# A change to a kernel

A Trainium2 kernel in raw Bass. Each change is traced through the code before it is run; then its result is given, and at the end why.

## The inputs

From the reference program:

~~~python
D_MODEL = 1024
BATCH = 1
SEQ = 512
DEPTH = 1
GRID_W = 64
CTX_LEN = 256
N_MIXERS = 4
EPS = 1e-6
N_MOD = 6
FNET_GROUPS = 4
FNET_GROUP_DIM = D_MODEL // FNET_GROUPS
NA_HEADS = 16
NA_HEAD_DIM = D_MODEL // NA_HEADS
NA_WIN_ROWS = 8
NA_WIN_COLS = 16
SG_CHUNK = 128
SG_GROUPS = 4
SG_DIM = D_MODEL
SG_GROUP_DIM = SG_DIM // SG_GROUPS
ATT_HEADS = 16
ATT_KV_HEADS = 4
ATT_GROUP = ATT_HEADS // ATT_KV_HEADS
ATT_HEAD_DIM = D_MODEL // ATT_HEADS
ATT_Q_BLOCK = 128
ROPE_THETA = 10000.0
FFN_DIM = 2816
FFN_CONV = 3
CONV_WIDTH = D_MODEL
CONV_K = 3
RET_HEADS = 4
RET_QK_DIM = D_MODEL // RET_HEADS
RET_V_DIM = 2 * RET_QK_DIM
RET_QK = RET_HEADS * RET_QK_DIM
RET_V = RET_HEADS * RET_V_DIM
CHUNK = 128
ROPE_BASE = 10000.0
D_FF = -(-8 * D_MODEL // (3 * 256)) * 256
IN_SIZES = (CONV_WIDTH, CONV_WIDTH, CONV_WIDTH, RET_QK, RET_QK, RET_V, RET_V, D_MODEL, D_MODEL)
N_IN = sum(IN_SIZES)
_drawn_inputs = setup_inputs
def setup_inputs(seed=0):
    out = dict(first_inputs(seed))
    for name, value in second_inputs(seed + 1).items():
        if name != "x":
            out[name + "_2"] = value
    return out
def setup_inputs(seed=0):
    import zlib
    import numpy as np
    out = dict(_drawn_inputs(seed))
    spreads = {}
    factors = {'b_mod': 3.503,
     'g_norm_mix': 8.0,
     'g_norm_ffn': 6.199,
     'b_ffn_conv': 21.598,
     'g_ret_2': 3.775}
    for name, (base, spread) in spreads.items():
        noise = np.random.default_rng([zlib.crc32(name.encode()), seed]).standard_normal(out[name].shape)
        drawn = base * np.exp(spread * noise) if base else spread * noise
        out[name] = jnp.asarray(drawn.astype(out[name].dtype))
    for name, factor in factors.items():
        out[name] = (out[name] * factor).astype(out[name].dtype)
    return out
~~~

## The kernel

This version passes the check below. Parts that the changes do not touch are left out, as marked.

~~~python
from contextlib import ExitStack
import numpy as np
import concourse.bass as bass
from concourse import mybir
P = 128
D = 1024
T = 512
KT = D // P
TT = T // P
FF = 2816
FT = FF // P
GROUP = 256
# ... lines 13 to 60 left out
FNET_TILES = [(m, slice(0, T)) for m in range(FNET_FULL)] + [(m, t_) for t_ in HALVES for m in range(FNET_FULL, KT)]
FNET_HALF = KT - FNET_FULL
FNET_RING = 6
FNET_BANKS = [2 + n % FNET_RING for n in range(len(FNET_TILES))]
# ... lines 65 to 130 left out
def earlier(p, by=1):
# ... lines 132 to 163 left out
def build(nc, t, out):
# ... lines 165 to 169 left out
    with ctx:
# ... lines 171 to 177 left out
        act_hi, act_lo = sb("act_hi", [P, KT, T], F32R), sb("act_lo", [P, KT, T], F32R)
# ... lines 179 to 202 left out
        ps = ctx.enter_context(nc.psum_tensor("ps", [P, 8, T], F32))
# ... lines 204 to 250 left out
        def t1_of(f, k):
            if f == 2:
                return [w[:, S_T1 + k // 2, HALVES[k % 2]] for w in (wide_hi, wide_lo)]
            return [w[:, k, HALVES[1]] for w in (act_hi, act_lo)]
        def moving(f, form, k):
            if form in T_AT[f]:
                return t_hi[f][:, k, T_AT[f][form], :], t_lo[f][:, k, T_AT[f][form], :]
            if form == F5:
                return t1_of(f, k)
            b, t_ = {F1: (k, HALVES[0]), F5: (k, HALVES[1]), F2: (QUAD + k, HALVES[0]), F3: (QUAD + k, HALVES[1])}[form]
            return act_hi[:, b, t_], act_lo[:, b, t_]
        def product_out(form, o):
            bank, half = {F1: (1, 0), F6: (7, 0), F2: ((4, 2)[o], 0), F3: ((4, 2)[o], 1), F7: ((5, 3)[o], 0), F5: ((5, 3)[o], 1),
                          F4: ((5, 3)[o], 0)}[form]
            return ps[:, bank, HALVES[half]]
        down_t_hi, down_t_lo = [t_view(gates_r, 0), t_view(act_hi, 0)], [t_view(gates_r, 6), t_view(act_lo, 0)]
        def down_sums(k):
            bank = DOWN_T_BANK[k]
            return ps[:, bank:bank + 2, :].rearrange("p s t -> p (s t)")[:, HALF:4 * HALF].rearrange("p (i t) -> p i t", i=3)
        def down_t1(k):
            return tmp[:, k % 4 // 2, HALVES[k % 2]]
        def down_rows(k):
            a = k // QUAD * KT + k % QUAD
            return a, a + QUAD
        def down_moving(form, p, k):
            c = p[2]
            if form in T_AT[0]:
                return down_t_hi[c][:, k, T_AT[0][form], :], down_t_lo[c][:, k, T_AT[0][form], :]
            a, b = down_rows(c * QUAD + k)
            row, t_ = {F1: (a, HALVES[0]), F5: (a, HALVES[1]), F2: (b, HALVES[0]), F3: (b, HALVES[1])}[form]
            return wide_hi[:, row, t_], wide_lo[:, row, t_]
        def down_bank(j):
            return (4, 2)[j % 2]
        def down_out(form, p):
            bank = down_bank(p[1] + 1)
            b, half = {F1: (1, 0), F6: (7, 0), F7: (1, 1), F5: (7, 1), F2: (bank, 0), F3: (bank, 1), F4: (bank + 1, 0)}[form]
            return ps[:, b, HALVES[half]]
        def sum6_psum(p):
            return ps[:, 0 if is_first(p) else 6, :]
        def gained_psum(m):
            return ps[:, 4 + m % 4, :]
        square_psum = ps[:, 1, :]
        def gate_psum(o):
            return ps[:, (4, 2)[o], :]
        def value_psum(o):
            return ps[:, (5, 3)[o], :]
        def raw_pair(p):
            slot = unit_slot(p[0] - 3, unit_of(p)) if p[0] >= 3 else (SEVEN[p[0]] + PAIR * p[2]) % RAW
            return [raw[:, slot + s, :] for s in range(PAIR)]
        def raw_pair_loaded(engine, p, s):
            f, e, o = p
            if f >= 3:
                engine.wait_ge(raw_loaded[unit_slot(f - 3, unit_of(p)) + s], unit_loads(f - 3, unit_of(p)))
                return
            slot = (SEVEN[f] + PAIR * o) % RAW + s
            if f == 0:
                engine.wait_ge(raw_loaded[slot], FNET_LOADS + 16 + 16 * e)
            else:
                engine.wait_ge(raw_loaded[slot], FNET_LOADS + LOADS[0 if f == 2 else 1] + 16 + 16 * (SEVEN[f] // RAW + e + o))
        def col(name, i=0):
            return cols[:, ds(i + AT[name] - EARLY, 1)]
        def early_cols(name, i, n):
            return early[:, AT[name] + i:AT[name] + i + n]
        def late_cols(name, n):
            return cols[:, AT[name] - EARLY:AT[name] - EARLY + n]
        def dft_rows(k):
            return raw[:, k // 2, k % 2 * T:(k % 2 + 1) * T]
        def u_tile(m):
            return tmp[:, 5 + m, :] if m < 2 else u_bank(m)
        def u_bank(m):
            return ps[:, 2 + m % U_BANKS, :]
        def f_even(m):
            return ps[:, F_BANK[m % 3], :]
        def f_odd(m):
            return ps[:, F_BANK[m % 3] + 1, :]
        def f_sine(m):
            return tmp[:, 0, (m % 2) * HALF:(m % 2 + 1) * HALF]
        def f_tile(m):
            return tmp[:, 1 + m % 3, :]
        def f32(ap):
            return ap.bitcast(F32)
        def gate_free_at(p):
            return number(p) * 2 + 1 if p[0] == 1 else number(p) * 3 + 3
        def mod_done(c, m):
            if c == 0:
                return KT + m + 1 - SHIFT_POOL
            q = MOD_ORDER.index(c)
# ... lines 338 to 344 stand in the diff
            return w[:, s0:s0 + 2, :].rearrange("p s t -> p (s t)")
        def fnet_weights(m):
            if m < SPLIT:
                return w_hi[:, m, :], w_lo[:, m, :]
            return flat(wide_hi, 2 * (m - SPLIT)), flat(wide_lo, 2 * (m - SPLIT))
        def first_weights(p):
            if p < SPLIT:
                return w_hi[:, p, :], w_lo[:, p, :]
            return flat(wide_hi, S_FIRST + 2 * (p - SPLIT)), flat(wide_lo, S_FIRST + 2 * (p - SPLIT))
        def fnet_slot(m):
            return (m + RAW - 1) % RAW
        x_loaded = [sem(f"x_loaded{i}") for i in range(TT)]
        dft_loaded = [sem(f"dft_loaded{i}") for i in range(2)]
        early_loaded, dftd_loaded, cols_loaded = (sem(n) for n in ("early_loaded", "dftd_loaded", "cols_loaded"))
        rope_loaded, xt_loaded, rel_loaded = sem("rope_loaded"), sem("xt_loaded"), sem("rel_loaded")
        modw_loaded = [sem(f"modw_loaded{i}") for i in range(MOD_SLOTS)]
        mod_early_loaded = [sem(f"mod_early_loaded{i}") for i in range(MOD_SLOTS)]
        fnet_hi_made, fnet_split = sem("fnet_hi_made"), sem("fnet_split")
        raw_loaded = [sem(f"raw_loaded{i}") for i in range(RAW)]
        dft_hi_made, dftd_hi_made, dft_split = sem("dft_hi_made"), sem("dftd_hi_made"), sem("dft_split")
        hi_made, split_done, panel_used = sem("hi_made"), sem("split_done"), sem("panel_used")
        consts_set = sem("consts_set")
        chain, act_chain = sem("chain"), sem("act_chain")
        silu_c_made, silu_row_made, silu_row_copied = sem("silu_c_made"), sem("silu_row_made"), sem("silu_row_copied")
        x_std, x_rstd = sem("x_std"), sem("x_rstd")
        xr_hi_made, xr_made = sem("xr_hi_made"), sem("xr_made")
        lg_exp = sem("lg_exp")
        mod_step, shift_product, shift_summed = (sem(n) for n in ("mod_step", "shift_product", "shift_summed"))
        res_scaled, keys_done, key_scale_made = sem("res_scaled"), sem("keys_done"), sem("key_scale_made")
        u_done, u_copied, u_hi_made, u_made = (sem(n) for n in ("u_done", "u_copied", "u_hi_made", "u_made"))
        dc_step = sem("dc_step")
        f_done, f_q_copied, f_made, f_hi_made, f_ready = (
            sem(n) for n in ("f_done", "f_q_copied", "f_made", "f_hi_made", "f_ready"))
        fnet_done, fnet_free = sem("fnet_done"), sem("fnet_free")
        res_squared, squares_added, norm_summed, norm_std, norm_rstd = (
            [sem(f"{n}{i}") for i in range(4)]
            for n in ("res_squared", "squares_added", "norm_summed", "norm_std", "norm_rstd"))
        normed, norm_hi_made, act_ready = sem("normed"), *(
            [sem(f"{n}{i}") for i in range(3)] for n in ("norm_hi_made", "act_ready"))
        up_done = sem("up_done")
        conv_step, silu_made, prod_made, prod_hi_made, wide_ready = (
            [sem(f"{n}{f}") for f in range(2)]
            for n in ("conv_step", "silu_made", "prod_made", "prod_hi_made", "wide_ready"))
        part_done = sem("part_done")
        kept_scaled, kept_copied = fnet_hi_made, fnet_split
        kept_loaded, kept_stored = xt_loaded, [early_loaded, dftd_loaded]
        product_done, form_summed, form_hi_made, form_lo_pool = x_loaded
        form_lo_dve, joined, half_copied, gained = mod_early_loaded
        t_summed, t_hi_made = dft_loaded
        t_ready = sem("t_ready")
        dn_done, dn_free = [sem("dn_done0"), sem("dn_done1")], [sem("dn_free0"), sem("dn_free1")]
        mix_done, mix_step, mix_free, mix_hi_made, mix_ready = (
            sem(n) for n in ("mix_done", "mix_step", "mix_free", "mix_hi_made", "mix_ready"))
        gate_done, gate_scaled, gate_free = sem("gate_done"), sem("gate_scaled"), sem("gate_free")
        decay_args, decay_made = sem("decay_args"), sem("decay_made")
        qk_done, rot_step, rot_made, rot_hi_made, rot_ready = (
            sem(n) for n in ("qk_done", "rot_step", "rot_made", "rot_hi_made", "rot_ready"))
        v_done, v_summed, v_mean, v_hi_made, v_ready = (sem(n) for n in ("v_done", "v_summed", "v_mean", "v_hi_made", "v_ready"))
        s_done, s_decayed, s_hi_made, s_ready = (sem(n) for n in ("s_done", "s_decayed", "s_hi_made", "s_ready"))
        mid_done, mid_free, mid_added = sem("mid_done"), sem("mid_free"), sem("mid_added")
        o_done, o_squared, o_added, o_summed, o_std, o_rstd = (
            sem(n) for n in ("o_done", "o_squared", "o_added", "o_summed", "o_std", "o_rstd"))
        gsw_done, gsw_scaled, gsw_silu, o_gated, ret_made, ret_hi_made, ret_ready = (
            sem(n) for n in ("gsw_done", "gsw_scaled", "gsw_silu", "o_gated", "ret_made", "ret_hi_made", "ret_ready"))
        merge_hi_made, merge_ready = sem("merge_hi_made"), sem("merge_ready")
        wo_done, wo_free = sem("wo_done"), sem("wo_free")
        out_gained, out_made, out_made_pool = (
            [sem(f"{n}{i}") for i in range(2)] for n in ("out_gained", "out_made", "out_made_pool"))
        out_stored = sem("out_stored")
        block = ctx.enter_context(nc.Block())
        @block.sync
        def _(sp):
            def view(w, k):
                return w.rearrange("(k p) n -> p k n", k=k)
            w_up = view(t["w_ffn_up"], KT)
            w_in = view(t["w_in_2"], KT)
            w_out_r = t["w_r_out_2"].rearrange("(h k p) n -> p h k n", h=HEADS, k=VT)
            def panel(p, slot, src, blocks):
                if isinstance(p, int) and HEAD0 <= p < HEAD0 + RAW:
                    pair_free(pair_of(2, MIXES - 2 + (p - HEAD0) // PAIR), (p - HEAD0) % PAIR)
# ... lines 425 to 473 left out
            sp.wait_ge(dc_step, DC_DONE)
# ... lines 475 to 633 left out
        def _(pool):
# ... lines 635 to 645 left out
            def fnet_lo(m):
                hi, lo = fnet_weights(m)
# ... lines 648 to 656 left out
            for m in range(KT):
                pool.wait_ge(f_hi_made, m + 1)
                pool.wait_ge(mod_step, mod_done(0, SHIFT_POOL + m // 2))
                nc.gpsimd.tensor_tensor(act_lo[:, m, 1:], f_tile(m)[:, 1:], f32(act_hi[:, m, 1:]), SUB).then_inc(f_ready, 1)
# ... lines 661 to 801 left out
                add5(unit[4])
                std_split(f, 8, 1)
                add7(unit[4])
                forms(4, 5)
                forms(5)
                pool.wait_ge(product_done, counted(PRODUCTS, unit[5], F6))
                std_split(f, 11, 0)
                std_split(f, 11, 1)
            pool_periods(1, FT)
            pool_down(1)
            for i in range(2):
                t_ = slice(i * HALF, (i + 1) * HALF)
                for m in range(OUT_POOL, KT):
                    pool.wait_ge(out_gained[i], m - OUT_POOL + 1)
                    pool.wait_ge(norm_std[3], 2 * i + 2)
                    nc.gpsimd.tensor_tensor(gates[:, m, t_], gates[:, m, t_], tmp[:, 2, t_], MUL).then_inc(out_made_pool[i], 1)
        @block.tensor
        def _(pe):
            mm = nc.tensor.matmul
            def product(o, w, wl, a, al, start, stop, opens=False):
                ins = mm(o, w, a, start=start, stop=False)
                if opens:
                    ins.then_inc(panel_used, 1)
                mm(o, wl, a, start=False, stop=False)
                return mm(o, w, al, start=False, stop=stop)
            def w_block(two, b, n=P):
                hi, lo = two if isinstance(two, tuple) else (w_hi[:, two, :], w_lo[:, two, :])
                return hi[:, b * n:(b + 1) * n], lo[:, b * n:(b + 1) * n]
            def tile(o, p, two, a_hi, a_lo, ready=None, k=KT, part=0, parts=1, again=False, between=None):
                if part == 0 and p is not None:
                    pe.wait_ge(split_done, p + 1)
                opens = p is not None and not (isinstance(p, int) and p == 0) and part == 0 and not again
                for b in range(k):
                    if ready:
                        pe.wait_ge(ready[0], ready[1] + b + 1)
                    ins = product(o, *w_block(two, parts * b + part), a_hi[:, b, :], a_lo[:, b, :], b == 0, b == k - 1,
                                  opens=opens and b == 0)
                    if between and b == between[0]:
                        between[1]()
                return ins
            def dft_tokens(tiles):
                for k in range(TT):
                    if tiles[0] == 0:
                        pe.wait_ge(xr_made, k + 1)
                        pe.wait_ge(dft_split, k + 1)
                    for m in tiles:
                        ins = product(u_bank(m), xr_hi[:, k, m * P:(m + 1) * P], xr_lo[:, k, m * P:(m + 1) * P],
                                      wide_hi[:, S_DFT + k, :], wide_lo[:, S_DFT + k, :], k == 0, k == TT - 1)
                        if k == TT - 1:
                            ins.then_inc(u_done, 1)
            pe.wait_ge(consts_set, 6)
            pe.wait_ge(early_loaded, 16)
            pe.wait_ge(silu_c_made, 1)
            for k in range(KT):
                ins = mm(silu_psum[:, k * P:(k + 1) * P], silu_c[:, k:k + 1].broadcast_to([P, P]), identity, start=True, stop=True)
            ins.then_inc(silu_row_made, 1)
            for k in range(WARM):
                mm(ps[:, 7, 0:P], ones[:, :], identity, start=True, stop=True)
            dft_tokens(range(4))
            dft_tokens([4])
            dft_tokens([5])
            for m in (6, 7):
                pe.wait_ge(u_copied, m - 5)
                dft_tokens([m])
            half = T // 2
            def features(o, m, part, c0, n):
                g, e = m // 2, m % 2
                sl = slice(part * GROUP + e * P, part * GROUP + (e + 1) * P)
                for k in range(2):
                    ins = product(o[:, 0:n], wide_hi[:, S_DFTD + k, sl], wide_lo[:, S_DFTD + k, sl],
                                  wide_hi[:, S_U + 2 * g + k, c0:c0 + n], wide_lo[:, S_U + 2 * g + k, c0:c0 + n],
                                  k == 0, k == 1)
                return ins
            pe.wait_ge(dft_split, TT + 1)
            for m in range(3):
                pe.wait_ge(u_made, 2 * m + 4)
                features(f_odd(m), m, 1, half, half)
            for m in range(3):
                features(f_even(m), m, 0, 0, half + 2).then_inc(f_done, 1)
            for m in range(3, KT):
# ... lines 882 to 895 stand in the diff
                pe.wait_ge(squares_added[0], FNET_FULL - 1 + (FNET_HALF - 1) * (i + 1))
                pe.wait_ge(res_squared[0], n)
                mm(ps[:, bank, halves[i]], ones[:, :], tmp[:, 0, halves[i]], start=True, stop=False)
                mm(ps[:, bank, halves[i]], ones[:, :], tmp[:, 1, halves[i]], start=False, stop=True).then_inc(norm_summed[0], 1)
            for n, (m, t_) in enumerate(FNET_TILES):
                if n >= FNET_RING:
                    pe.wait_ge(fnet_free, n - FNET_RING + 1)
# ... lines 903 to 911 stand in the diff
            def norm(n, banks, tokens=slice(0, T)):
                pe.wait_ge(squares_added[n], KT - 1)
                if len(banks) == 2:
                    mm(ps[:, banks[1], tokens], ones[:, :], tmp[:, 1, tokens], start=True, stop=False)
                    mm(ps[:, banks[1], tokens], eps_ones[:, :], tmp[:, 0, tokens], start=False, stop=True)
                mm(ps[:, banks[0], tokens], ones[:, :], tmp[:, 0, tokens], start=True, stop=True).then_inc(norm_summed[n], 1)
            def ffn_up():
                def pair(j, u):
                    for s in range(PAIR):
                        if s == 0:
                            pe.wait_ge(conv_step[0], j * 3 - 3)
                        else:
                            pe.wait_ge(wide_ready[0], j - 1)
                        tile(ps[:, 2 * u + s, :], j * PAIR + UP + s, s, act_hi, act_lo).then_inc(up_done, 1)
                def first(p, b, i, opens=False):
                    t_ = halves[i]
                    return product(ps[:, p, t_], *w_block(first_weights(p), b), act_hi[:, b, t_], act_lo[:, b, t_],
                                   b == 0, b == KT - 1, opens=opens)
                for b in range(KT):
                    pe.wait_ge(act_ready[0], b + 1)
                    for p in range(FIRST):
                        if b == 0:
                            pe.wait_ge(split_done, p + 1)
                        first(p, b, 0)
                    if b == 3:
                        half_sums(1, 4)
                for pair_ in ((0, 1), (2, 3)):
                    for b in range(KT):
                        pe.wait_ge(act_ready[0], KT + b + 1)
                        for p in pair_:
                            ins = first(p, b, 1, opens=p >= 2 and b == 0 or p == 3 and b == KT - 1)
                            if b == KT - 1:
                                ins.then_inc(up_done, 1)
                with pe.Fori(1, EIGHT // 2) as i:
                    for u in range(2):
                        pair(i * 2 + u, u)
            def seven_up(f):
                def products(form, p, ready=None):
                    for k in range(QUAD):
                        if ready:
                            pe.wait_ge(ready[0], ready[1] + k + 1)
                        sl = slice(k * P, (k + 1) * P)
                        ins = product(product_out(form, p[2]), form_hi(form, p)[:, sl], form_lo(form, p)[:, sl], *moving(f, form, k),
                                      k == 0, k == QUAD - 1)
                    ins.then_inc(product_done, 1)
                def bank_free(form, p):
                    first, second = is_first(p), isinstance(p[1], int) and p == (1, 0, 1)
                    if first and form in (F6, F2, F5):
                        pe.wait_ge(act_ready[2], {F6: 8, F2: 5, F5: 6}[form])
                    elif first and form == F1:
                        pe.wait_ge(squares_added[2], KT - 2)
                    elif begins(p) and f == 2 and form == F1:
                        pe.wait_ge(mix_ready, 2)
                    elif begins(p) and f == 2 and form == F6:
                        pe.wait_ge(t_ready, T_MADE[2] + 2 * QUAD)
                    elif begins(p) and form == F1:
                        pe.wait_ge(wide_ready[0], EIGHT - 1)
                    elif begins(p) and form == F6:
                        pe.wait_ge(t_ready, QUAD)
                    elif begins(p) and form == F5:
                        pe.wait_ge(t_ready, 2 * QUAD)
                    elif form == F1 and not first:
                        pe.wait_ge(half_copied, LOADED + turn(p))
                    elif form == F6:
                        pe.wait_ge(joined, joined_at(earlier(p), "u"))
                    elif f == 2 and form in (F7, F2):
                        mix_bank_free(form, number(p))
                    elif form == F7 and second:
                        pe.wait_ge(norm_std[2], 1)
                    elif form == F7 and not first:
                        pe.wait_ge(wide_ready[f], number(earlier(p, 2)) + 1)
                    elif form == F2 and not second:
                        pe.wait_ge(conv_step[f], gate_free_at(earlier(p, 2)))
                    elif form == F4:
                        pe.wait_ge(joined, joined_at(p, "vw"))
                def mix_bank_free(form, n):
                    kind, j = MIX_PAIRS[n - 2] if n >= 2 else (None, None)
                    value = form == F7
                    if n < 2:
                        pe.wait_ge(gate_free, EIGHT_GATES - 3 + 2 * n + value)
# ... lines 992 to 1025 left out
            def down_panel(f, q, k, two, p, order, start=False, stop=False, a0=None):
# ... lines 1027 to 1029 left out
                for n, (o, c) in enumerate(order):
# ... lines 1031 to 1040 left out
                    ins = product(ps[:, QUAD * (1 - q) + o, :], *w_block(two, c * QUAD + o), a_hi, a_lo, start and c == 0, stop and c == 1,
# ... lines 1042 to 1059 left out
            def std_tile(f, u, s, out, tokens=slice(0, T), start=True, stop=True, again=False, between=None,
# ... lines 1061 to 1064 left out
                for b in blocks or range(n):
                    if j == 0:
                        pe.wait_ge(wide_ready[f], k0 + b + 1)
                    for i, t_ in enumerate(halves if halved and b == 0 else [tokens]):
                        o = out[:, t_] if halved and b == 0 else out
                        ins = product(o, *w_block(s, b), wide_hi[:, k0 + b, t_], wide_lo[:, k0 + b, t_],
# ... lines 1071 to 1074 left out
            def strassen_unit(f, p):
                j, c = p[1] + 1, p[2]
                last_up = pair_of(f, FT - 1)
                for form in PRODUCTS["later"]:
# ... lines 1079 to 1093 left out
                    for k in range(QUAD):
# ... lines 1095 to 1099 left out
                        ins = product(down_out(form, p), form_hi(form, p)[:, sl], form_lo(form, p)[:, sl], *down_moving(form, p, k),
# ... lines 1101 to 1157 left out
            def conv_tiles(j):
                for s in range(3):
# ... lines 1160 to 1162 left out
                    tile(ps[:, CONV_BANK[j][s], :], MIX + u, u % 2, act_hi, act_lo,
# ... lines 1164 to 1169 left out
            for g in range(EIGHT_GATES):
# ... lines 1171 to 1179 left out
                tile(ps[:, EIGHT_GATE_BANK[g], :], MIX + u, u % 2, act_hi, act_lo).then_inc(gate_done, 1)
# ... lines 1181 to 1189 left out
            def head_projections(h, base):
                first_head = isinstance(h, int) and h == 0
                for u in range(2 * QT):
# ... lines 1193 to 1203 left out
                    tile(ps[:, u, :], base + u, u % 2, act_hi, act_lo).then_inc(qk_done, 1)
# ... lines 1205 to 1208 left out
                for u in range(VT):
# ... lines 1210 to 1212 left out
                    for n, (a, c) in enumerate(order):
                        k = 2 * u + c
                        wh, wl = w_block(u % 2, c, V)
                        sl = slice(a * P, (a + 1) * P)
                        ins = product(ps[:, 4 + a, :], act_hi[:, k, sl], act_lo[:, k, sl], wh, wl, k == 0, k == KT - 1, opens=n == 0)
                        if u == VT - 1 and c == 1:
                            ins.then_inc(v_done, 1)
            def scores(h):
                pe.wait_ge(rot_ready, h * 2 * QT + 2 * QT)
                for a in range(TT):
                    sl = slice(a * P, (a + 1) * P)
                    for k in range(QT):
                        ins = product(ps[:, a, :], wide_hi[:, S_K + k, sl], wide_lo[:, S_K + k, sl],
                                      wide_hi[:, S_Q + k, :], wide_lo[:, S_Q + k, :], k == 0, k == QT - 1)
                    ins.then_inc(s_done, 1)
            def attend(h):
                pe.wait_ge(v_ready, h * TT + TT)
                for e in range(VT):
                    sl = slice(e * P, (e + 1) * P)
                    for k in range(TT):
                        if e == 0:
                            pe.wait_ge(s_ready, h * TT + k + 1)
                        ins = product(ps[:, 4 + e, :], wide_hi[:, S_V + k, sl], wide_lo[:, S_V + k, sl],
                                      wide_hi[:, S_S + k, :], wide_lo[:, S_S + k, :], k == 0, k == TT - 1)
                    ins.then_inc(o_done, 1)
            def head_gate(h, base):
                pe.wait_ge(mid_free, h * KT + KT)
                for e in range(VT):
                    if e >= 2:
                        pe.wait_ge(gsw_scaled, e - 1)
                    tile(ps[:, e % 2, :], base + e, e % 2, act_hi, act_lo).then_inc(gsw_done, 1)
                    if e == 0:
                        out_sum(h)
            def ret_out(h, base, last=False):
                ret_hi, ret_lo = (w[:, S_RET:S_RET + VT, :] for w in (wide_hi, wide_lo))
                if last:
                    pe.wait_ge(gsw_scaled, VT - 1)
                    pe.wait_ge(o_std, HEADS)
                    for m, k in [(m, k) for ks in (range(VT - 1), [VT - 1]) for m in range(2) for k in ks]:
# ... lines 1252 to 1256 left out
                        ins = product(ps[:, m, :], *w_block((base + m // 2) % 2, 2 * k + m % 2), ret_hi[:, k, :], ret_lo[:, k, :],
# ... lines 1258 to 1298 left out
        def _(act):
# ... lines 1300 to 1332 left out
            def fnet_hi(m):
                slot = fnet_slot(m)
                act.wait_ge(raw_loaded[slot], 16 * (m // RAW + 1))
                hi_of(fnet_weights(m)[0], raw[:, slot, :], fnet_hi_made)
# ... lines 1337 to 1354 left out
            def f_hi(m):
                act.wait_ge(f_made, 3 * (m + 1))
                act.wait_ge(shift_summed, m // 2 + 1)
                hi_of(act_hi[:, m, 1:], f_tile(m)[:, 1:], f_hi_made)
                if m == 0:
                    shift_sum(3)
            for m in range(KT):
# ... lines 1362 to 1364 left out
                do(f_sine(m), f_odd(m)[:, 0:T // 2], ACT.Identity).then_inc(f_q_copied, 1)
# ... lines 1366 to 1369 left out
            act.wait_ge(dc_step, DC_DONE)
            do(dc_column(act_hi), dc_psum, ACT.Identity).then_inc(dc_step, 1)
# ... lines 1372 to 1390 left out
            def gained_hi(n, m, gain):
                hi_of(act_hi[:, m, :], res[:, m, :], norm_hi_made[n], scale=gain)
# ... lines 1393 to 1395 left out
            def token_copies(f, k):
# ... lines 1397 to 1399 left out
                do(ps[:, bank, :], f32(act_hi[:, k, :]), ACT.Identity)
                do(ps[:, bank + 1, halves[1]], f32(act_hi[:, QUAD + k, halves[1]]), ACT.Identity).then_inc(gained, 1)
# ... lines 1402 to 1581 left out
            def first_hi(p):
                act.wait_ge(raw_loaded[p], FNET_LOADS + 16)
                if p < SPLIT:
                    act.wait_ge(fnet_done, p + 1)
# ... lines 1586 to 1604 left out
            for i, t_ in enumerate(halves):
                std(0, tmp[:, 2, :], 4 if i else 3, t_, i + 1)
                for k in range(KT):
                    act.wait_ge(normed, i * KT + k + 1)
                    hi_of(act_hi[:, k, t_], tmp[:, NORMED[k % 3], t_], norm_hi_made[0], bias=mod[:, 3 * KT + k:3 * KT + k + 1])
# ... lines 1610 to 1720 left out
            for m in range(KT):
# ... lines 1722 to 1724 left out
                hi_of(act_hi[:, m, tokens], res[:, m, tokens], norm_hi_made[2], scale=col("g_ffn_2", m))
# ... lines 1726 to 1728 left out
                if m < QUAD:
                    hi_of(act_hi[:, m, halves[1]], t_sums[1][:, 0, :], t_hi_made)
# ... lines 1731 to 1881 left out
        def _(dve):
# ... lines 1883 to 1957 left out
            def shift_columns():
# ... lines 1959 to 1964 left out
                ins.then_inc(dc_step, 1)
            half = T // 2
            for m in range(KT):
                even, odd, f = f_even(m), f_sine(m), f_tile(m)
                if m >= 3:
                    dve.wait_ge(f_ready, m - 2)
                dve.wait_ge(f_q_copied, m + 1)
# ... lines 1972 to 1979 left out
            dve.wait_ge(dc_step, DC_HI_MADE)
            tt(dc_column(act_lo), dc_psum, f32(dc_column(act_hi)), SUB).then_inc(dc_step, 1)
# ... lines 1982 to 1990 left out
            def gained_lo(n, m, gain):
                dve.wait_ge(norm_hi_made[n], m + 1)
                stt(out=act_lo[:, m, :], in0=res[:, m, :], scalar=gain, in1=f32(act_hi[:, m, :]), op0=MUL, op1=SUB
# ... lines 1994 to 1998 left out
            def fnet_residual(n):
                m, t_ = FNET_TILES[n]
                dve.wait_ge(fnet_done, n + 1)
                stt(out=res[:, m, t_], in0=ps[:, FNET_BANKS[n], t_], scalar=mod[:, 2 * KT + m:2 * KT + m + 1],
# ... lines 2003 to 2012 left out
            dve.wait_ge(f_ready, KT)
# ... lines 2014 to 2185 left out
            def token_parts(f, k):
# ... lines 2187 to 2189 left out
                tt(t1_sum(f, k), b12, f32(act_lo[:, k, halves[1]]), ADD)
                tt(b11, b11, f32(act_lo[:, k, halves[0]]), ADD)
                link(tt(b22, b22, f32(act_lo[:, QUAD + k, halves[1]]), ADD))
            def token_sums(f, k):
# ... lines 2194 to 2199 left out
                link(tt(t4, f32(act_hi[:, QUAD + k, halves[0]]), b22, SUB))
                tt(t4, t4, f32(act_lo[:, QUAD + k, halves[0]]), ADD).then_inc(t_summed, 1)
# ... lines 2202 to 2265 left out
            for i, t_ in enumerate(halves):
                rstd(0, tmp[:, 2, :], i + 1, t_)
                for k in range(KT + 1):
# ... lines 2269 to 2274 left out
                    if k:
                        dve.wait_ge(norm_hi_made[0], n)
                        stt(out=act_lo[:, k - 1, t_], in0=tmp[:, NORMED[(k - 1) % 3], t_], scalar=mod[:, 3 * KT + k - 1:3 * KT + k],
                            in1=f32(act_hi[:, k - 1, t_]), op0=ADD, op1=SUB).then_inc(act_ready[0], 1)
# ... lines 2279 to 2498 left out
            def late_lo(m):
                dve.wait_ge(t_hi_made, LOADED + T_MADE[1] + m + 1)
                if m < QUAD:
                    tt(act_lo[:, m, halves[1]], t_sums[1][:, 0, :], f32(act_hi[:, m, halves[1]]), SUB).then_inc(t_ready, 1)
# ... lines 2503 to 2505 left out
            for m in range(KT):
# ... lines 2507 to 2511 left out
                tt(act_lo[:, m, tokens], gained_psum(m)[:, tokens], f32(act_hi[:, m, tokens]), SUB).then_inc(act_ready[2], 1)
# ... lines 2513 to 2747 left out
~~~

## The check

Each version is built for the chip and then run in the instruction-level simulator with its race detector on. The run must end, and the outputs must be finite and agree with the reference within bounds. A version can fail by a data race, a semaphore race, a deadlock, NaN or inf, wrong values, a read of memory that it has not written, or a refusal by the build. The simulator fills memory that was never written with NaN and refuses most reads of bytes that still belong to an earlier tile. The race detector takes semaphore waits and drains, with what follows from them, as order. Queue order serves between TensorE's matmuls and transposes, except in the row-tile case below; on another engine it does not order a compute instruction's write after an earlier compute instruction's read, whatever the distance. It also counts as data races, when nothing orders them, two engines on one PSUM bank and 32-partition quadrant, reads included; two matmuls from different row tiles of one tiling mode into one bank and quadrant; and two Pool instructions in which different Q7 cores both read or both write the same 16 partitions, the cores being counted from each operand's start partition. A wait on an engine's compute instruction covers its earlier compute instructions. Most reads of SBUF or PSUM bytes last written under another tensor's name are refused, padding included.

## Change 1, to the kernel above

~~~diff
--- before.py
+++ after.py
@@ -338,7 +338,7 @@
             return q * KT + m + 1 + (KT - SHIFT_POOL if q else 0)
         CONV_BANK = ((4, 5, 6), (7, 2, 3))
         EIGHT_GATE_BANK = (4, 5, 4, 5, 2, 3)
-        dc_psum = ps[:, 3, 0:KT]
+        dc_psum = ps[:, 5, 0:KT]
         def dc_column(w):
             return w[:, :, 0:1].rearrange("p k o -> p (k o)")
         def flat(w, s0):
@@ -882,14 +882,15 @@
                 pe.wait_ge(f_made, 3 * (m - 2))
                 features(f_even(m), m, 0, 0, half + 2)
                 features(f_odd(m), m, 1, half, half).then_inc(f_done, 1)
+            pe.wait_ge(f_q_copied, KT - 1)
             pe.wait_ge(f_made, 3 * (KT - 2))
             pe.wait_ge(dc_step, DC_SUMMED)
-            for m in range(KT):
+            def dc_column_of(m):
                 g, e = m // 2, m % 2
                 for k in range(2):
                     c0 = k * 2 * GROUP + e * P
                     ins = mm(dc_psum[:, m:m + 1], raw[:, 2, c0:c0 + P], udc[:, 2 * g + k:2 * g + k + 1], start=k == 0, stop=k == 1)
-            ins.then_inc(dc_step, 1)
+                return ins
             halves = HALVES
             def half_sums(i, bank):
                 n = FNET_FULL + FNET_HALF * (i + 1)
@@ -903,9 +904,18 @@
                 pe.wait_ge(fnet_split, m + 1)
                 if n == 0:
                     t_ = halves[1]
-                    tile(ps[:, FNET_BANKS[n], t_], None, fnet_weights(m), act_hi[:, :, t_], act_lo[:, :, t_], (f_ready, 0))
+                    for b in range(KT):
+                        pe.wait_ge(f_ready, b + 1)
+                        product(ps[:, FNET_BANKS[n], t_], *w_block(fnet_weights(m), b), act_hi[:, b, t_], act_lo[:, b, t_],
+                                b == 0, b == KT - 1)
+                        ins = dc_column_of(b)
+                    ins.then_inc(dc_step, 1)
+                    continue
+                if n == 1:
+                    tile(ps[:, FNET_BANKS[n], halves[1]], None, fnet_weights(m), act_hi[:, :, halves[1]], act_lo[:, :, halves[1]])
                     pe.wait_ge(dc_step, DC_READY)
                     t_ = halves[0]
+                    tile(ps[:, FNET_BANKS[0], t_], None, fnet_weights(0), act_hi[:, :, t_], act_lo[:, :, t_]).then_inc(fnet_done, 1)
                 tile(ps[:, FNET_BANKS[n], t_], None, fnet_weights(m), act_hi[:, :, t_], act_lo[:, :, t_]).then_inc(fnet_done, 1)
                 if n == len(FNET_TILES) - 3:
                     half_sums(0, 3)
~~~

### Trace

1. The hunks.
- Hunk 1: `dc_psum` moves from `ps[:, 3, 0:KT]` to `ps[:, 5, 0:KT]`.
- Hunk 2: adds `pe.wait_ge(f_q_copied, KT - 1)`. The dc loop becomes `dc_column_of(m)`, and its `dc_step` increment leaves this place.
- Hunk 3: for n == 0 the `halves[1]` tile is unrolled with `dc_column_of(b)` after each product, then `dc_step` is incremented and the loop continues. For n == 1 the order is tile 1 `halves[1]`, the wait for `DC_READY`, tile 0 `halves[0]`, tile 1 `halves[0]`. It touches banks `FNET_BANKS[0]` = 2, `FNET_BANKS[1]` = 3, bank 5, `fnet_done`, `f_ready`, `fnet_split`.

2. Accumulation groups.
- For n = 0, the group in bank 2, columns 256:512, has `start` at b = 0 and stays open until b = 7.
- Each `dc_column_of(b)` starts a group in bank 5. The Trainium skill, PSUM page, states that a first matmul clears the written-bits of the bank holding its output, and only that bank. The bank 2 group keeps its bits.
- Inside bank 5, column m gets k = 0 (start) then k = 1 back to back, so each start meets only finished columns.
- For n = 1: bank 3 half 1, then bank 2 half 0, then bank 3 half 0. Each group closes before the next starts in its bank, and a start clears bits, not data. No wrong sum arises here.

3. Who else holds bank 5 when the dc matmuls begin? `F_BANK` is left out. The printed code constrains it: each `f_even`/`f_odd` pair is `F_BANK[m % 3]` and that plus 1.
- The passing code wrote bank 3 after only `f_made >= 3*(KT-2)` = 18, which is tiles 0..5 finished. Tiles 6 (m % 3 = 0) and 7 (m % 3 = 1) could still be read then. So bank 3 is in the pair of m % 3 = 2, or in no pair.
- The new wait `f_q_copied >= 7` covers ScalarE's `do(f_sine(m), f_odd(m)[:, 0:T // 2], ...)` for m = 0..6. That fits bank 5 being `f_odd(6)`, with `f_even(6)` in bank 4.
- VectorE reads `even` from PSUM, while `odd` is `f_sine(m)` in SBUF. With that layout ScalarE's copy is the last read of bank 5, and the new wait orders it.
- If bank 5 were tile 7's bank, the first dc matmul would be ordered only by `f_ready >= 1`, which says nothing of tile 7. The printed lines do not fix the value. The added wait is consistent with tile 6.

4. Is there a cycle through `dc_step`? The increment now follows `pe.wait_ge(f_ready, 8)`.
- `f_ready` comes from Pool after `f_hi_made >= m+1` and `mod_step`.
- On ScalarE, `act.wait_ge(dc_step, DC_DONE)` stands at line 1370, after the m loop at 1361. Lines 1366 to 1369 are left out. The trailing `f_hi` calls either finish there or come after the wait.
- If `f_hi(7)` came after line 1370, TensorE would wait for `f_ready >= 8`, which needs `f_hi(7)`, which needs `DC_DONE`. The printed lines show `f_hi` defined before the loop and no call after line 1371; lines 1372 to 1390 are also left out.
- On VectorE the `f_made` loop precedes `dve.wait_ge(dc_step, DC_HI_MADE)`, so all of `f_made` comes first.
- On SP, `sp.wait_ge(dc_step, DC_DONE)` guards later loads, as `raw[:, 2]` is read by the dc matmuls. Step 5 follows this one.

5. What does TensorE now need before `DC_DONE`? It needs `fnet_split >= 1` (n = 0, m = 0) and `f_ready >= 8`. Before the change TensorE itself waited on neither before the dc matmuls.
- `fnet_split` follows `fnet_lo(0)`, `fnet_hi(0)` and `raw_loaded[fnet_slot(0)]`, with `fnet_slot(0) = RAW - 1`.
- The slot shift puts tile 0 in the last slot, tile 1 in slot 0, tile 2 in slot 1 and tile 3 in slot 2. Slot 2 holds the dc operand, so the load gated by `DC_DONE` is for tile 3 or later, unless `RAW` is 3. With `dft_rows` in slots 0 and 1 and the dc table in slot 2, the shift only makes sense if slot `RAW - 1` is free early.
- The SP lines 425 to 473 lie before the wait and are left out. So are the positions of `fnet_hi(0)` on ScalarE and `fnet_lo(0)` on Pool (lines 648 to 656, before the `f_ready` loop).
- Any `fnet_lo` standing before Pool's `f_ready` loop needs its `fnet_hi`. If that `fnet_hi` came after ScalarE's `DC_DONE` wait, or needed a gated load, a cycle would form, since `f_ready` is a precondition of `DC_DONE`. No printed line shows this.

6. Between `DC_DONE` and `DC_READY`, TensorE needs `fnet_split >= 2`. Tile 1 sits in slot 0. ScalarE's copy and VectorE's subtraction need only `dc_step`, as printed, so `DC_READY` does not depend on TensorE's progress here. `fnet_split >= 2` arrives whenever the load and split complete. Nothing printed makes those wait on `fnet_done`.

7. Readers of `dc_psum` against later TensorE writes.
- ScalarE reads bank 5 after `DC_DONE`. VectorE reads it after `DC_HI_MADE`, so the two are ordered.
- Meanwhile TensorE writes bank 3 half 1 for n = 1. That would have collided with the old bank 3 location; with bank 5 it does not.
- Bank 5 is next written at n = 3 (`2 + 3 % 6`), after `pe.wait_ge(dc_step, DC_READY)` at n = 1. That wait covers VectorE's read.

8. Is bank 3 free at n = 1 before `DC_READY`? TensorE has waited `f_ready >= 8`, which follows `f_hi(7)` and so `f_made >= 24`. Every f-tile read is behind it. Bank 2 at n = 0 is first written at the same point as before, after `f_made >= 18` and `f_ready >= 1`.

9. `act_hi` and `act_lo`.
- The `halves[1]` products read columns 256:512. The dc writes touch column 0 only, so they are disjoint.
- Both `halves[0]` tiles come after `DC_READY`.
- The n = 1 `halves[1]` tile has no `ready` argument, and `f_ready >= 8` was already waited at n = 0.

10. Counts.
- `fnet_done`: n = 0 gives none, n = 1 gives two, with tile 0 first and tile 1 second. `dve.wait_ge(fnet_done, n + 1)` still means tile n is complete. Both halves are, since matmuls complete in program order according to the Trainium skill, TensorE page.
- `dc_step` gets one TensorE increment, on the last dc matmul, after `DC_SUMMED` as before.
- The branch n == 1 assumes tile 1 is full width, so `FNET_FULL >= 2`. The value is left out. If it were 1, tile 1's `t_` would be `halves[0]` and tile 1 half 1 would be computed twice, with later tiles unchanged.
- `continue` skips only the final tile call and the `half_sums` test for n = `len - 3`, which is not 0.

11. Neighbouring instructions. The dc matmuls have plain 128-row operands and full 128 output partitions, and they write a different bank than the products around them. No row-tile conflict arises. The first increment to `fnet_done` comes after the dc reads of `raw[:, 2]` and `udc`, so later reuse is ordered no worse than before.

12. Weighing. No fault follows from the printed lines. The riskiest new access is the first dc matmul into bank 5, against the last read of the f tile in that bank; `pe.wait_ge(f_q_copied, KT - 1)` closes it if bank 5 is `f_odd(6)`. The second risk is a deadlock, because `DC_DONE` now stands behind TensorE's waits for `f_ready >= 8` and `fnet_split >= 1`, whose producers' positions are partly left out. The forecast is a pass, with deadlock and a bank race as the remaining possibilities.

Verdict before the run: it passes the check (chance of passing: 66 in 100).

### Result

The version passed the check. It also gave the right result on a Trainium2 chip.

## Why change 1 passed

A near version failed with a data race:

~~~text
PsumBankConflict: PSUM bank conflict (core 0): PE WRITE(ps) and the earlier Activation READ(ps) both use PSUM bank 3, partitions 0-31, and nothing orders them: the earlier instruction is Activation instruction #49 and engine PE is only synchronized with Activation instructions through #48.
Prior Instruction I-9070 : ACT Activation wait:S[dc_step]>=2 out=[dt.float32r@act_hi_set:[[4096, 128], [512, 8]]] in=[dt.float32@ps_set+1536:[[4096, 128], [1, 8]], 0, 1, 0] func=ActivationFunctionType.Identity  update:S[dc_step]++1
[cut]
~~~

From that version to this one:

~~~diff
--- before.py
+++ after.py
@@ -339,5 +339,5 @@
         CONV_BANK = ((4, 5, 6), (7, 2, 3))
         EIGHT_GATE_BANK = (4, 5, 4, 5, 2, 3)
-        dc_psum = ps[:, 3, 0:KT]
+        dc_psum = ps[:, 5, 0:KT]
         def dc_column(w):
             return w[:, :, 0:1].rearrange("p k o -> p (k o)")
@@ -883,4 +883,5 @@
                 features(f_even(m), m, 0, 0, half + 2)
                 features(f_odd(m), m, 1, half, half).then_inc(f_done, 1)
+            pe.wait_ge(f_q_copied, KT - 1)
             pe.wait_ge(f_made, 3 * (KT - 2))
             pe.wait_ge(dc_step, DC_SUMMED)
~~~

The easiest place to break was the new n == 1 tile `ps[:, FNET_BANKS[n], halves[1]]`, which TensorE writes before `pe.wait_ge(dc_step, DC_READY)`. `FNET_BANKS[1]` is 2 + 1 % 6 = 3. The increment after the last `dc_column_of(b)` releases ScalarE's `do(dc_column(act_hi), dc_psum, ACT.Identity)` at just that moment.

In the near version `dc_psum` was still `ps[:, 3, 0:KT]`. The message names that copy: I-9070 waits on `dc_step`, reads `ps_set+1536` (3 × 512) and writes `act_hi`. The TensorE write is cut from the message, but the printed code leaves one candidate: that tile is the only write to bank 3 between the `dc_step` increment and the `DC_READY` wait. Columns 0:8 and 256:512 are disjoint, but the check and the Trainium skill, PSUM page, both state the rule per bank and quadrant: two engines there collide whatever the addresses. The original kernel was protected because its bank 3 tile came after the `DC_READY` wait.

`dc_psum = ps[:, 5, 0:KT]` keeps it right. The next tile in bank 5 is n = 3, behind `DC_READY`, which follows ScalarE's copy and VectorE's subtraction.

`pe.wait_ge(f_q_copied, KT - 1)` orders ScalarE's `f_odd` copies for m = 0..6 before the first dc matmul. It likely frees bank 5, but `F_BANK` is not printed and no version without this wait alone is shown.

The trace in hindsight. Step 7 decided it: bank 3 half 1 "would have collided with the old bank 3 location; with bank 5 it does not". Step 12 named the earlier tenant of bank 5 as riskiest instead. 

Step 3 rested on the unprinted `F_BANK` and inferred `f_odd(6)`; steps 4 to 6 rested on left-out producer positions; step 10 on the unprinted `FNET_FULL`. The pass settles that no cycle forms through `DC_DONE` and that the detector finds bank 5's earlier reads ordered. It does not give the value of `F_BANK`.

To carry over. When a matmul tile is hoisted above a semaphore wait in raw Bass, list every ScalarE or VectorE PSUM read that the wait covered and compare banks, not columns. When a small PSUM result moves to another bank, find the wait for that bank's last reader and the wait before its next writer.
